# A change to a kernel

A Trainium2 kernel in raw Bass. Each change is traced through the code before it is run; then its result is given, and at the end why.

## The inputs

From the reference program:

~~~python
D_MODEL = 1024
BATCH = 1
SEQ = 1024
DEPTH = 1
DEC_BATCH = 8
DEC_SEQ = 1
PAST_LEN = 2048
PAGE_SIZE = 128
HEAD_DIM = 64
DIL_GROUPS = ((128, 1), (512, 4), (2048, 16))
N_GROUPS = 3
HEADS_PER_GROUP = 4
N_DIL_HEADS = N_GROUPS * HEADS_PER_GROUP
DIL_WIDTH = N_DIL_HEADS * HEAD_DIM
DIL_OUT = HEADS_PER_GROUP * HEAD_DIM
BLOCK = 128
POOL_WINDOWS = (2, 4, 8, 16)
POOL_GROUP = 128
POOL_WIDTH = POOL_GROUP * len(POOL_WINDOWS)
POOL_STATE = max(POOL_WINDOWS) - 1
MEM_LEN = 256
MEM_HEADS = 4
MEM_HEAD_DIM = 128
MEM_WIDTH = MEM_HEADS * MEM_HEAD_DIM
N_BUCKETS = 32
MAX_DISTANCE = 2048
D_FF = 2816
N_BRANCH = 3
IN_COLS = 3 * DIL_WIDTH + POOL_WIDTH + MEM_WIDTH + N_BRANCH * D_MODEL
EPS = 1e-6
NEG_INF = -1e30
kernel_name = "hybrid_dilated_pool_memory_decoder_step"
_drawn_inputs = setup_inputs
def setup_inputs(seed: int = 0) -> dict:
    key = jax.random.key(seed)
    ks = iter(jax.random.split(key, 40))
    f32 = jnp.float32
    def nrm(shape, scale):
        return jax.random.normal(next(ks), shape, f32) * scale
    def gain(shape):
        return 1.0 + nrm(shape, 0.1)
    D = D_MODEL
    inp = {}
    inp["x_prompt"] = nrm((BATCH, SEQ, D), 1.0)
    inp["x_sample"] = nrm((DEC_BATCH, DEC_SEQ, D), 1.0)
    for g, (win, dil) in enumerate(DIL_GROUPS):
        inp["cache_win%d_kv" % g] = nrm((DEPTH, DEC_BATCH, min(win, PAST_LEN), 2, HEADS_PER_GROUP, HEAD_DIM), 1.0)
    inp["state_pool"] = nrm((DEPTH, DEC_BATCH, POOL_STATE, POOL_WIDTH), 1.0)
    inp["cache_mem_kv"] = nrm((DEPTH, DEC_BATCH, MEM_LEN, 2, MEM_HEADS, MEM_HEAD_DIM), 1.0)
    inp["mem_prompt"] = nrm((BATCH, MEM_LEN, D), 1.0)
    inp["rel_bias"] = nrm((N_BUCKETS, N_DIL_HEADS), 0.5)
    inp["g_ffn1"] = gain((DEPTH, D))
    inp["w1_gate"] = nrm((DEPTH, D, D_FF), D ** -0.5)
    inp["w1_up"] = nrm((DEPTH, D, D_FF), D ** -0.5)
    inp["w1_down"] = nrm((DEPTH, D_FF, D), D_FF ** -0.5)
    inp["g_mix"] = gain((DEPTH, D))
    inp["w_in"] = nrm((DEPTH, D, IN_COLS), D ** -0.5)
    inp["w_pool"] = nrm((DEPTH, len(POOL_WINDOWS), POOL_GROUP, POOL_GROUP), POOL_GROUP ** -0.5)
    inp["pool_scale"] = gain((DEPTH, POOL_WIDTH))
    inp["g_mem"] = gain((DEPTH, D))
    inp["w_mem_kv"] = nrm((DEPTH, D, 2 * MEM_WIDTH), D ** -0.5)
    inp["w_oa"] = nrm((DEPTH, DIL_OUT, D), DIL_OUT ** -0.5)
    inp["w_ob"] = nrm((DEPTH, POOL_WIDTH, D), POOL_WIDTH ** -0.5)
    inp["w_oc"] = nrm((DEPTH, MEM_WIDTH, D), MEM_WIDTH ** -0.5)
    inp["w_out"] = nrm((DEPTH, D, D), D ** -0.5)
    inp["g_ffn2"] = gain((DEPTH, D))
    inp["w2_gate"] = nrm((DEPTH, D, D_FF), D ** -0.5)
    inp["w2_up"] = nrm((DEPTH, D, D_FF), D ** -0.5)
    inp["w2_down"] = nrm((DEPTH, D_FF, D), D_FF ** -0.5)
    inp["g_final"] = gain((D,))
    return inp
def setup_inputs(seed=0):
    import zlib
    import numpy as np
    out = dict(_drawn_inputs(seed))
    spreads = {}
    factors = {}
    for name, (base, spread) in spreads.items():
        noise = np.random.default_rng([zlib.crc32(name.encode()), seed]).standard_normal(out[name].shape)
        drawn = base * np.exp(spread * noise) if base else spread * noise
        out[name] = __import__('jax').numpy.asarray(drawn.astype(out[name].dtype))
    for name, factor in factors.items():
        out[name] = (out[name] * factor).astype(out[name].dtype)
    return out
~~~

## The kernel

This version passes the check below. Parts that the changes do not touch are left out, as marked.

~~~python
from contextlib import ExitStack
import math
import numpy as np
import concourse.bass as bass
from concourse import mybir
F32 = mybir.dt.float32
F32R = mybir.dt.float32r
ALU = mybir.AluOpType
ACT = mybir.ActivationFunctionType
AX_X = mybir.AxisListType.X
P = 128
D = 1024
SEQ = 1024
NS = 8
T = SEQ + NS
KD = D // P
CHUNKS = ((0, 352), (352, 352), (704, 328))
NCH = len(CHUNKS)
CH = CHUNKS[0][1]
TB = SEQ // P
F = 2816
EPS = 1e-6
G_FFN1, G_MIX, G_MEM, G_FFN2, G_FINAL = range(5)
GAIN_ROWS = 5 * KD
NPOOL = 4
class Count:
    def __init__(self, eng, sem, base=0):
        self.eng, self.sem, self.base, self.n = eng, sem, base, 0
    def then_wait(self, ins):
        self.n += 1
        ins.then_inc(self.sem, 1)
        self.eng.wait_ge(self.sem, self.base + self.n)
SEMS = []
def clear_semaphores(nc, keep=()):
    nc.clear_and_free_semaphores([sem for sem in SEMS if sem not in keep])
    SEMS[:] = keep
    nc.all_engine_barrier()
class Stage:
    def __init__(self, nc, name):
        self.nc, self.name, self.ctx = nc, name, ExitStack()
    def __enter__(self):
        return self
    def __exit__(self, *e):
        return self.ctx.__exit__(*e)
    def sbuf(self, name, shape, dt=F32):
        return self.ctx.enter_context(self.nc.sbuf_tensor(f"{self.name}_{name}", shape, dt))
    def sem(self, name):
# ... lines 48 to 55 stand in the diff
    return slice(0, CHUNKS[c][1])
class Stream:
    def __init__(self, nc, ctx):
        self.raw = ctx.enter_context(nc.sbuf_tensor("stream_raw", [P, KD, 2 * P], F32))
        self.high, self.low = ([ctx.enter_context(nc.sbuf_tensor(f"stream_{part}{t}", [P, KD, P], F32R))
                                for t in range(2)] for part in ("high", "low"))
        self.arrived = nc.alloc_semaphore("stream_arrived")
        self.rounded = nc.alloc_semaphore("stream_rounded")
        self.split = nc.alloc_semaphore("stream_split")
        self.base = 0
    def load(self, sp, n, w, col, i=None):
        if not isinstance(n, int) or n > 0:
            sp.wait_ge(self.split, 2 * n)
        first = col if i is None else col(i)
        sp.dma_start(self.raw[:, :, :], w[:, :, bass.ds(first, 2 * P)]).then_inc(self.arrived, 16)
    def load_all(self, sp, pairs, w, cols, then):
        with sp.Fori(1, pairs) as i:
            self.load(sp, self.base + i, w, cols, i)
        if then is not None:
            self.load(sp, self.base + pairs, *then)
    def split_high(self, act, n, t):
        act.wait_ge(self.arrived, 16 * (n + 1))
        act.activation(self.high[t][:, :, :], self.raw[:, :, t * P:(t + 1) * P], ACT.Copy).then_inc(self.rounded, 1)
    def split_low(self, dve, n, t):
        dve.wait_ge(self.rounded, n * 2 + (t + 1))
        dve.tensor_tensor(self.low[t][:, :, :], self.raw[:, :, t * P:(t + 1) * P], self.high[t][:, :, :].bitcast(F32),
                          ALU.subtract).then_inc(self.split, 1)
class Parts:
    def __init__(self, st, m, which):
        self.m, self.which = m, which
        self.high = st.sem("part_high")
        self.low = st.sem("part_low")
    def gain(self, k):
        return self.m.gain[:, self.which * KD + k:self.which * KD + k + 1]
    def scalar_high(self, act, k, c):
        act.activation(self.m.uh[:, k, chunk(c)], self.m.x[:, k, chunk(c)], ACT.Copy,
                       scale=self.gain(k)).then_inc(self.high, 1)
    def vector_low(self, dve, count, k, c):
        dve.wait_ge(self.high, count)
        dve.scalar_tensor_tensor(self.m.ul[:, k, chunk(c)], self.m.x[:, k, chunk(c)], self.gain(k),
                                 self.m.uh[:, k, chunk(c)].bitcast(F32), ALU.mult, ALU.subtract).then_inc(self.low, 1)
BIAS_BLOCK = 4
def load_tokens(nc, m, i, gains, first, early):
    with Stage(nc, "load") as st:
        tok = st.sbuf("tok", [P, TB + 1, D])
        junk = st.sbuf("junk", [P, 2, D])
        stat = st.sbuf("stat", [P, 3, TB + 1])
        diag = st.sbuf("diag", [P, 2, P])
        grow = st.sbuf("grow", [GAIN_ROWS + NPOOL, P])
        rel = st.sbuf("rel", [32, NG * HG])
        hot = st.sbuf("hot", [32, 2, NG, REACH + 1])
# ... lines 107 to 124 left out
        block = st.block()
# ... lines 126 to 288 left out
    def __init__(self, st, m, which, banks, sq=None, ssum=None):
# ... lines 290 to 341 left out
class Rights:
    SHAPE = (P, 2 * (len(ORDER) - 1), K2 * QW)
    def __init__(self, st, m, which, side="left"):
        self.m, self.which = m, which
        with m.nc.sbuf_tensor(f"{st.name}_rights_full", self.SHAPE, F32, side=side) as self.extra_full:
            pass
        self.space = ExitStack()
        self.extra = self.space.enter_context(m.nc.sbuf_tensor(f"{st.name}_rights", self.SHAPE, F32R, side=side))
# ... lines 350 to 460 left out
class Lefts:
    def __init__(self, st, m, w_gate, w_up, entry):
# ... lines 463 to 466 left out
        stream = [m.stream.high, m.stream.low]
# ... lines 468 to 473 left out
        self.base = m.raw_base
    def block(self, row, k_half):
        return self.m.stream.raw[:, k_half * K2:(k_half + 1) * K2, row * P:(row + 1) * P]
# ... lines 477 to 485 left out
    def arrived(self, engine, q):
        engine.wait_ge(self.m.raw_in, 16 * (self.base + q + 1))
# ... lines 488 to 513 left out
ROUNDS = (5, 3, 2, 1, 6, 7, 4)
# ... lines 515 to 594 left out
class Rounds:
    RING = 6
    STEPS = len(ROUNDS) * PAIRS
    GROUPS = 2 * HO
# ... lines 599 to 602 left out
    def __init__(self, st, m, pieces):
        self.m, self.pieces = m, pieces
        shape = [P, self.RING, WIDE]
        with m.nc.sbuf_tensor(f"{st.name}_left_raw", shape, F32) as self.left_raw:
# ... lines 607 to 610 left out
        with m.nc.sbuf_tensor(f"{st.name}_right_raw", shape, F32) as self.right_raw:
# ... lines 612 to 652 left out
        half, block = self.X_ORDER[n]
# ... lines 654 to 705 left out
        half, block = INTO[ROUNDS[r]]
# ... lines 707 to 714 left out
class Seam:
    BANKS = (3, 4, 5, 6)
    WHOLE = [(o, n, (0, 1)) for m_half, n in ((0, 0), (0, 1), (1, 1)) for o in range(m_half * HO, m_half * HO + HO)]
    FIRST = [(o, 0, (0,)) for o in range(HO, KD)]
# ... lines 719 to 737 left out
    def block(self, t, o, n, js):
        whole = t[:, o, :].rearrange("p (j n c) -> p j n c", j=2, n=2)
        return whole[:, js[0]:js[-1] + 1, n, :]
# ... lines 741 to 753 left out
        act.activation(self.block(self.m.uh, o, n, js), self.block(self.m.x, o, n, js), ACT.Copy, scale=self.gain(o)
                       ).then_inc(self.high, 1)
# ... lines 756 to 776 left out
    def tensor(self, pe, c):
        u, self.unit = self.unit, self.unit + 1
        before = len(self.WHOLE + self.FIRST)
        if u == 0:
            pe.wait_ge(self.low, before)
        if u == 1:
            pe.wait_ge(self.low, before + HO)
        if u == 1:
            pe.wait_ge(self.summed, before - 2)
# ... lines 786 to 826 left out
class Finish(Rounds):
# ... lines 828 to 939 left out
    def turn(self, pe, b, ks):
        before = self.GROUPS * (len(ROUNDS) - 1)
        for k in ks:
            late = k - HO + 1 if k >= HO else 0
            needed = before if b < 4 else before + HO if b < self.LATE else before + HO + late
# ... lines 945 to 1091 left out
def ffn(nc, m, name, which, w_gate, w_up, w_down, rest, next_norm, then, outputs=None, entry=None, block=None, early=None):
    with Stage(nc, name) as st:
# ... lines 1094 to 1118 left out
        stream = m.stream
# ... lines 1120 to 1127 left out
        def _(sp):
# ... lines 1129 to 1149 left out
            for q in range(SIDES):
# ... lines 1151 to 1157 left out
                elif then is not None:
                    sp.wait_ge(lefts.ready, ALL * SIDES)
                    stream.load(sp, stream.base, *then)
# ... lines 1161 to 1206 left out
        def _(act):
# ... lines 1208 to 1217 left out
            def after(q, j, n):
# ... lines 1219 to 1253 left out
            for q in range(SIDES):
                for j in range(2):
                    prepare = other_half if q == 0 and j == 0 else None
                    for n in range(ALL):
# ... lines 1258 to 1260 left out
                        after(q, j, n)
# ... lines 1262 to 1270 left out
            for s in range(2, down.STEPS):
                r, p = divmod(s, PAIRS)
                down.scalar(act, s)
                if then is not None and s in (6, 8):
                    act.wait_ge(product_done, done(SIDES - 1, 1, ALL - 1))
                    stream.split_high(act, stream.base, s // 2 - 3)
# ... lines 1277 to 1281 left out
        def _(dve):
# ... lines 1283 to 1286 left out
            def take(q, j, n):
# ... lines 1288 to 1337 left out
            for q in range(SIDES):
                for j in range(2):
                    prepare = other_half if q == 0 and j == 0 else None
                    for n in range(ALL):
                        if prepare and rest and n == 3:
                            dve.wait_ge(rest.norm.meaned, NCH)
                        take(q, j, n)
# ... lines 1345 to 1363 left out
            for s in range(3, down.STEPS):
                r, p = divmod(s, PAIRS)
                down.vector(dve, s)
                if then is not None and s in (6, 8):
                    stream.split_low(dve, stream.base, s // 2 - 3)
# ... lines 1369 to 1414 left out
GROUPS = ((128, 1), (512, 4), (2048, 16))
NG = len(GROUPS)
HG = 4
DH = 64
GW = HG * DH
QKV = NG * GW
NPOOL = 4
POOL_W = NPOOL * P
MH = 4
MEM = 256
MEM_W = MH * P
Z_COL = 3 * QKV
QM_COL = Z_COL + POOL_W
GATE_COL = QM_COL + MEM_W
NEG = -1e30
REACH = 128
RES = GW + 2 * HG
class Product:
    def __init__(self, st, m, w, cols, pairs, then, banks=2 * NCH):
        self.banks = banks
        self.m, self.w, self.cols, self.pairs, self.then = m, w, cols, pairs, then
        self.base = m.stream.base
        self.done = st.sem("product_done")
        self.taken = st.sem("product_taken")
    def load(self, sp):
        self.m.stream.load_all(sp, self.pairs, self.w, self.cols, self.then)
    def tensor_pair(self, pe, i, ready=None, after=None, rest=None, before=None):
        stream = self.m.stream
        for n in range(2 * NCH):
            t, c = divmod(n, NCH)
            if before is not None:
                before(n)
            if c == 0:
                pe.wait_ge(stream.split, (self.base + i) * 2 + (t + 1))
            if rest is not None:
                rest.tensor(pe, c)
            pe.wait_ge(self.taken, i * (2 * NCH) + (n + 1))
            for k in range(KD):
                if ready is not None and t == 0:
                    pe.wait_ge(ready[c], k + 1)
                last = product(pe, self.m.ps[:, n % self.banks, width(c)], stream.high[t][:, k, :], stream.low[t][:, k, :],
                               self.m.uh[:, k, chunk(c)], self.m.ul[:, k, chunk(c)], k == 0, k == KD - 1)
            last.then_inc(self.done, 1)
            if after is not None:
                after(n)
    def tensor(self, pe, rest=None):
        with pe.Fori(0, self.pairs) as i:
            self.tensor_pair(pe, i, rest=rest)
    def scalar_next(self, act, i, t):
        act.wait_ge(self.done, i * (2 * NCH) + (t + 1) * NCH)
        self.m.stream.split_high(act, self.base + i + 1, t)
    def scalar(self, act):
        with act.Fori(0, self.pairs) as i:
            for t in range(2):
# ... lines 1469 to 1482 stand in the diff
    def vector(self, dve, take, rest=None):
        self.vector_start(dve)
        if rest is not None:
            rest.vector(dve)
            rest.vector_inverts(dve, range(NCH))
        with dve.Fori(0, self.pairs) as i:
            self.vector_pair(dve, i, take)
    def tensor_with(self, pe, side, rest=None):
        for i in range(self.pairs):
            self.tensor_pair(pe, i, rest=rest, before=lambda n: side.tensor(pe, i * (2 * NCH) + n))
    def scalar_with(self, act, side):
        for i in range(self.pairs):
            for t in range(2):
                for c in range(NCH):
                    side.scalar(act, i * (2 * NCH) + t * NCH + c)
                self.scalar_next(act, i, t)
    def vector_with(self, dve, take, side):
        self.vector_start(dve)
        for i in range(self.pairs):
            self.vector_pair(dve, i, take, before=lambda n: side.vector(dve, i * (2 * NCH) + n))
    def tensor_beside(self, pe, beside, rest=None):
        for i in range(self.pairs):
            self.tensor_pair(pe, i, after=lambda n: beside(i * (2 * NCH) + n), rest=rest)
    def vector_beside(self, dve, take, beside):
        for i in range(self.pairs):
            self.vector_pair(dve, i, take, after=lambda n: beside(i * (2 * NCH) + n))
    def close(self):
        self.m.stream.base += self.pairs
def scaled(dve, m, c, out, src):
    return dve.tensor_tensor(out, src, m.rstd[:, chunk(c)], ALU.mult)
def blocks_of(g):
    in_residue = SEQ // GROUPS[g][1] // P
    return [(b, in_residue > 1 and b % in_residue != 0) for b in range(TB)]
class Space:
    def __init__(self, tensor, size):
        self.tensor, self.size, self.at = tensor, size, 0
    def tile(self, *shape):
        n = math.prod(shape)
        flat = self.tensor[:, self.at:self.at + n]
        self.at += n
        assert self.at <= self.size
        if len(shape) == 1:
            return flat
        if len(shape) == 2:
            return flat.rearrange("p (a b) -> p a b", a=shape[0])
        return flat.rearrange("p (a b c) -> p a b c", a=shape[0], b=shape[1])
FRONT_COLS = ([QM_COL + i * (2 * P) for i in range(MH // 2)] +
              [i * QKV + g * GW for g in range(NG) for i in range(3)] +
              [Z_COL + i * (2 * P) for i in range(NPOOL // 2)])
UNITS = 2 * NCH
PAIR_G = [MH // 2 + 3 * g for g in range(NG + 1)]
BESIDE_SIZE = 9220
OUTER_SIZE = KD * T
U_JOBS = UNITS * PAIR_G[0] + 1
U_GROUP = [UNITS * PAIR_G[g + 1] + 2 for g in range(NG)]
def front(nc, m, i, o, w_in, then, rest):
    with Stage(nc, "front") as st:
        beside = st.sbuf("beside", [P, BESIDE_SIZE])
        second, third = (Space(beside, BESIDE_SIZE) for _ in range(2))
        outer = Space(m.outer, OUTER_SIZE)
        q, kt, v = outer.tile(MH, T), outer.tile(MH, MEM), outer.tile(MEM // P, MEM_W)
        m.z = m.outer[:, 0:Z_SIZE].rearrange("p (k t) -> p k t", k=NPOOL)
        qkv_even = Space(m.x_flat, KD * T).tile(6, SEQ)
        qkv = [qkv_even, Space(m.outer, OUTER_SIZE).tile(6, SEQ), qkv_even]
        keys = MemoryKeys(st, m, kt, v)
        jobs = MemoryJobs(st, m, second, keys, q, kt, v, i["cache_mem_kv"])
        tiles = AttentionTiles(third)
        groups = []
        for g in range(NG):
            groups.append(Attention(st, m, g, qkv[g], tiles, o[f"new_win{g}_kv_prompt"], jobs,
                                    groups[-1] if groups else None))
        pairs = len(FRONT_COLS)
# ... lines 1555 to 1561 stand in the diff
            if i >= PAIR_G[NG]:
                k = (i - PAIR_G[NG]) * 2 + t
                return scaled(dve, m, c, m.z[:, k, PAD + CHUNKS[c][0]:PAD + CHUNKS[c][0] + CHUNKS[c][1]], src)
            g, part = divmod(i - PAIR_G[0], 3)
            return take_group(dve, m, g, part, t, c, qkv[g], src)
        def takes_start(dve, n):
            if n == UNITS * PAIR_G[0]:
                dve.wait_ge(keys.x_stored, 16)
            if n == UNITS * PAIR_G[1]:
                dve.wait_ge(jobs.prompt.stored, 16 * TB)
            if n == UNITS * PAIR_G[NG]:
                dve.memset(m.z[:, :, 0:PAD], 0.0)
        @block.sync
        def _(sp):
            for n in range(1, pairs):
                m.stream.load(sp, main.base + n, w_in, FRONT_COLS[n])
            m.stream.load(sp, main.base + pairs, *then)
        @block.tensor
        def _(pe):
            def sides(u):
                if u < U_JOBS:
                    keys.tensor(pe, u)
                if u >= U_JOBS:
                    jobs.tensor(pe, u - U_JOBS)
                for g in range(NG):
                    if u >= U_GROUP[g]:
                        groups[g].tensor(pe, u - U_GROUP[g])
            for n in range(pairs):
                main.tensor_pair(pe, n, rest=rest if n == 0 else None, before=lambda u: sides(n * UNITS + u))
        @block.scalar
        def _(act):
            rest.scalar(act)
            for n in range(pairs):
                for t in range(2):
                    for c in range(NCH):
                        u = n * UNITS + t * NCH + c
                        if u < U_JOBS:
                            keys.scalar(act, u)
                        if u >= U_JOBS:
                            jobs.scalar(act, u - U_JOBS)
# ... lines 1602 to 1608 stand in the diff
                if u >= U_JOBS:
                    jobs.vector(dve, u - U_JOBS)
                for g in range(NG):
                    if u >= U_GROUP[g]:
                        groups[g].vector(dve, u - U_GROUP[g])
                takes_start(dve, u)
            main.vector_start(dve)
            rest.vector(dve)
            def before(n, u):
                sides(n * UNITS + u)
# ... lines 1619 to 1625 stand in the diff
            jobs.gpsimd(gp, groups[0])
            for g in range(NG):
                groups[g].gpsimd(gp, groups[g + 1] if g + 1 < NG else None)
            for g in range(NG - 1):
                groups[g].stores_over(gp)
        main.close()
    return groups[NG - 1]
def take_group(dve, m, g, part, t, c, qkv, src):
    dil = GROUPS[g][1]
    n_l = (min(CHUNKS[c][0] + CHUNKS[c][1], SEQ) - CHUNKS[c][0]) // dil
    l0 = CHUNKS[c][0] // dil
    if c == NCH - 1:
        dve.tensor_tensor(m.s_qkv[:, part * (2 * NG) + (2 * g + t), :], src[:, SEQ - CHUNKS[c][0]:], m.rstd[:, SEQ:T],
                          ALU.mult)
    out = qkv[:, part * 2 + t, :].rearrange("p (r l) -> p r l", r=dil)[:, :, l0:l0 + n_l]
    by = m.rstd[:, CHUNKS[c][0]:CHUNKS[c][0] + n_l * dil]
    return dve.tensor_tensor(out, src[:, 0:n_l * dil].rearrange("p (l r) -> p r l", r=dil),
                             by.rearrange("p (l r) -> p r l", r=dil), ALU.mult)
class AttentionTiles:
    def __init__(self, space):
        self.kv = space.tile(Attention.RING, 2 * GW)
        self.bias = space.tile(HG, 2 * P)
        self.logit = space.tile(HG, 2 * P)
        self.prob = space.tile(HG, 2 * P)
        self.turned = space.tile(2, HG, P)
        self.neg = space.tile(HG)
        self.res = space.tile(Attention.RESULTS, RES)
        self.bias_raw = space.tile(HG, 2 * P)
class Attention:
    RING = 3
    RESULTS = 4
    def __init__(self, st, m, g, qkv, tiles, new_kv, jobs, prev):
        self.m, self.g, self.qkv, self.jobs, self.prev = m, g, qkv, jobs, prev
        self.dil = GROUPS[g][1]
        self.length = SEQ // self.dil
        self.blocks = blocks_of(g)
        self.pace = 2 if any(own for _, own in self.blocks) else 1
        self.parts = max(1, P // self.length)
        self.kv_bank = 7 if self.pace == 2 else 5
        self.kv_out = new_kv.rearrange("a n t c h d -> (a n t) (c h d)")
        self.kv, self.bias, self.logit, self.prob = tiles.kv, tiles.bias, tiles.logit, tiles.prob
        self.turned, self.neg, self.res, self.bias_raw = tiles.turned, tiles.neg, tiles.res, tiles.bias_raw
        self.bias_in = st.sem(f"g{g}_bias_in")
        self.bias_ready = st.sem(f"g{g}_bias_ready")
        self.kv_turned = st.sem(f"g{g}_kv_turned")
        self.kv_taken = st.sem(f"g{g}_kv_taken")
        self.scored = st.sem(f"g{g}_scored")
        self.logits = st.sem(f"g{g}_logits")
        self.maxed = st.sem(f"g{g}_maxed")
        self.negated = st.sem(f"g{g}_negated")
        self.exped = st.sem(f"g{g}_exped")
# ... lines 1677 to 1806 left out
    def stores_over(self, engine):
        for i in range(self.RING):
            self.kv_over(engine, i)
        for i in range(self.RESULTS):
            self.res_over(engine, i)
    def copy_keys(self, act, b):
# ... lines 1813 to 1815 left out
        before = b - self.RING
        if before >= 0:
            act.wait_ge(self.weighed, before + self.pace)
            if self.keeps[before]:
                act.wait_ge(self.kv_stored[b % self.RING],
                            16 * self.parts * sum(self.keeps[b % self.RING:before + 1:self.RING]))
# ... lines 1822 to 2099 left out
class SampleMemory:
# ... lines 2101 to 2103 left out
    ROUNDS, STRIP = 2, 32
# ... lines 2105 to 2290 left out
class Late:
    def __init__(self, st, m, high, low, sources):
# ... lines 2293 to 2296 left out
        self.before = [sum((SLOTS + 1) * kt for _, kt in BRANCHES[:j]) for j in range(len(BRANCHES))]
# ... lines 2298 to 2327 left out
    def vector(self, dve, j, q):
        kt = BRANCHES[j][1]
        for k in range(kt):
            dve.wait_ge(self.rounded, self.before[j] + q * kt + k + 1)
# ... lines 2332 to 2334 left out
    def ready(self, pe, j, c):
        q = next(q for q in range(SLOTS + 1) if self.columns(q).stop >= CHUNKS[c][0] + CHUNKS[c][1])
        pe.wait_ge(self.split, self.before[j] + (q + 1) * BRANCHES[j][1])
# ... lines 2338 to 2341 left out
def blend(nc, m, i, o, w_in, w_o, w_out, next_norm, then, attended, block):
    with Stage(nc, "blend") as st:
# ... lines 2344 to 2350 left out
        with nc.sbuf_tensor("blend_mix", [P, KD, T], F32, side="right") as mix:
            with nc.sbuf_tensor("blend_late_l", [P, most, T], F32R, side="right") as late_low:
                pass
        rights = Rights(st, m, next_norm, "right")
        pool = PoolCombine(st, m, Space(m.outer, OUTER_SIZE), i["state_pool"], i["w_pool"], o["new_pool_prompt"],
                           o["new_pool_sample"])
        samples = SampleAttention(st, nc, m, Space(m.outer, OUTER_SIZE), [i[f"cache_win{g}_kv"] for g in range(NG)],
                                  [o[f"new_win{g}_kv_sample"] for g in range(NG)], pool)
        late = Late(st, m, late_high, late_low, ((m.mem_out, m.s_mem, None, None),
                            (m.pool_out, m.s_pool, (pool.pool_stored, 16 * NPOOL), (pool.s_copied, 1)),
                            (m.att_out, m.s_att, (pool.att_stored, 16), (samples.att_taken, 4))))
        m.x = m.outer[:, :].rearrange("p (k t) -> p k t", k=KD)
        o_in = st.sem("o_in")
        o_high = st.sem("o_high")
        o_split = st.sem("o_split")
        gate_done = st.sem("gate_done")
        scaled_sem = st.sem("scaled")
        gated = st.sem("gated")
        o_done = st.sem("o_done")
        own = st.sem("own")
        mixed = st.sem("mixed")
        mix_high = st.sem("mix_high")
        mix_low = [st.sem(f"mix_low{c}") for c in range(NCH)]
        x_back = st.sem("x_back")
        out_in = [st.sem(f"out_in{t}") for t in range(2)]
        first_rows_in = st.sem("first_rows_in")
        lefts_rounded, lefts_ready = st.sem("lefts_rounded"), st.sem("lefts_ready")
        steps = len(BRANCHES) * BRANCH_STEPS
        pairs = steps // 2
        out_pairs = NCH * (KD // 2)
        out_units = NCH * KD
        proj = Product(st, m, w_out, None, out_pairs, then)
        proj.base += pairs
        norm = Norm(st, m, next_norm, (6, 7, 6), sq=gate[:, 0:2, :], ssum=spare)
        stream, base = m.stream, m.stream.base
        units = 2 * NCH
        def branch(s):
            return s // BRANCH_STEPS
        def sides(s, n):
            u = s * units + n
            jobs = []
            if U_POOL <= u < U_SAMPLE:
                jobs.append((pool, u - U_POOL))
            if u >= U_SAMPLE:
                jobs.append((samples, u - U_SAMPLE))
            return jobs
        def tile_of_x(n):
            return m.x[:, n % KD, chunk(n // KD)]
        @block.sync
        def _(sp):
            def load_o(p):
                j, n = divmod(p, BRANCH_STEPS // 2)
                if p:
                    sp.wait_ge(o_split, 2 * p)
# ... lines 2405 to 2410 stand in the diff
                if n == 1 and j:
                    late.load(sp, j, o_done)
                stream.load(sp, base + p, w_in, GATE_COL + BRANCHES[j][0] * D + n * 2 * P)
                load_o(p)
            stream.load(sp, proj.base, w_out, 0)
            for n in range(2, out_units):
                o, t = n % KD, n % 2
                sp.wait_ge(stream.split, 2 * proj.base + n - 1)
                sp.dma_start(stream.raw[:, :, t * P:(t + 1) * P], w_out[:, :, o * P:(o + 1) * P]).then_inc(out_in[t], 16)
            for t, landed in enumerate((first_rows_in, m.raw_in)):
                sp.wait_ge(stream.split, 2 * proj.base + out_units - 1 + t)
                sp.dma_start(stream.raw[:, :, t * P:(t + 1) * P], then[:, :, t * P:(t + 1) * P]).then_inc(landed, 16)
        @block.tensor
        def _(pe):
            def gate_units(s):
                t = s % 2
                pe.wait_ge(stream.split, base * 2 + s + 1)
                for c in range(NCH):
                    pe.wait_ge(mixed, NCH * s + c + 1)
                    for k in range(KD):
                        last = product(pe, m.ps[:, c, width(c)], stream.high[t][:, k, :], stream.low[t][:, k, :],
                                       m.uh[:, k, chunk(c)], m.ul[:, k, chunk(c)], k == 0, k == KD - 1)
                    last.then_inc(gate_done, 1)
                    for job, u in sides(s, c):
                        job.tensor(pe, u)
            def branch_units(s):
                t, j = s % 2, branch(s)
                kt = BRANCHES[j][1]
                pe.wait_ge(o_split, s + 1)
                for c in range(NCH):
                    if s % BRANCH_STEPS == 0:
                        late.ready(pe, j, c)
                    pe.wait_ge(scaled_sem, NCH * s + c + 1)
                    for k in range(kt):
                        last = product(pe, m.ps[:, c, width(c)], o_h[t][:, k, :], o_l[t][:, k, :],
                                       late.high[:, k, chunk(c)], late.low[:, k, chunk(c)], k == 0, k == kt - 1)
                    last.then_inc(o_done, 1)
                    for job, u in sides(s, NCH + c):
                        job.tensor(pe, u)
            for s in range(steps):
                gate_units(s)
                branch_units(s)
            pe.wait_ge(samples.att_taken, 4)
            for n in range(out_units):
                c, t = n // KD, n % 2
                if n < NCH:
                    pe.wait_ge(mixed, NCH * steps + n + 1)
                pe.wait_ge(stream.split, 2 * proj.base + n + 1)
                pe.wait_ge(proj.taken, n + 1)
                for k in range(KD):
                    if n % KD == 0:
                        pe.wait_ge(mix_low[c], k + 1)
                    last = product(pe, m.ps[:, n % proj.banks, width(c)], stream.high[t][:, k, :], stream.low[t][:, k, :],
                                   m.uh[:, k, chunk(c)], m.ul[:, k, chunk(c)], k == 0, k == KD - 1)
                last.then_inc(proj.done, 1)
                if c and n % KD == MEAN_UNIT:
                    norm.tensor_mean(pe, c - 1, c * KD)
        @block.scalar
        def _(act):
            def high(s):
                t, j = s % 2, branch(s)
                kt = BRANCHES[j][1]
                act.wait_ge(o_in, (s // 2 + 1) * 16)
                if s >= 2:
                    act.wait_ge(o_done, NCH * (s - 1))
                act.activation(o_h[t][:, 0:kt, :], raw_o[:, 0:kt, t * P:(t + 1) * P], ACT.Copy).then_inc(o_high, 1)
            def mix_parts(c, ks):
                for k in ks:
                    act.wait_ge(mixed, NCH * (steps - KD + k + 1) + c + 1)
                    act.activation(m.uh[:, k, chunk(c)], mix[:, k, chunk(c)], ACT.Copy).then_inc(mix_high, 1)
            def step(s):
                j, first, last = branch(s), s % BRANCH_STEPS == 0, s == steps - 1
                for c in range(NCH):
                    if first and c < 2:
                        for q in ((0, 1), (2, 3, SLOTS))[c]:
                            late.scalar(act, j, q, o_done)
                    act.wait_ge(scaled_sem, NCH * s + c + 1)
                    act.activation(gate[:, c, width(c)], gate[:, c, width(c)], ACT.Sigmoid).then_inc(gated, 1)
                    for job, u in sides(s, c):
                        job.scalar(act, u)
                    if last and c < 2:
                        mix_parts(c, range(KD - 1))
                if last:
                    mix_parts(0, (KD - 1,))
                    mix_parts(1, (KD - 1,))
                stream.split_high(act, base + s // 2 + 1, s % 2)
                for c in range(NCH):
                    for job, u in sides(s, NCH + c):
# ... lines 2499 to 2504 stand in the diff
            for s in range(steps):
                step(s)
            act.wait_ge(o_done, NCH * steps)
            prepare = rights.scalar_steps(act, 0)
            for n in range(out_units):
                c = n // KD
                if n + 2 < out_units:
                    t = n % 2
                    act.wait_ge(proj.done, n + 1)
                    act.wait_ge(out_in[t], 16 * (n // 2 + 1))
                    act.activation(stream.high[t][:, :, :], stream.raw[:, :, t * P:(t + 1) * P], ACT.Copy
                                   ).then_inc(stream.rounded, 1)
                act.wait_ge(proj.taken, proj.banks + n + 1)
                norm.scalar_square(act, n, n % 2, tile_of_x(n), c)
                if n == out_units - 2:
                    act.wait_ge(proj.done, n + 1)
                    act.wait_ge(first_rows_in, 16)
                    for k_half in range(2):
                        ks = slice(k_half * K2, (k_half + 1) * K2)
                        act.activation(stream.high[0][:, ks, :], stream.raw[:, ks, 0:P], ACT.Copy
                                       ).then_inc(lefts_rounded, 1)
                if n < KD:
                    mix_parts(NCH - 1, (n,))
                if c == 1 and n % KD == MEAN_UNIT or n == out_units - 1:
                    norm.scalar_root(act, c - 1)
                if n == RIGHTS_UNITS[0]:
                    for part in mix_low:
                        act.wait_ge(part, KD)
                if n in RIGHTS_UNITS:
                    next(prepare)
        @block.vector
        def _(dve):
            order = Count(dve, own)
            def low(s):
                t, kt = s % 2, BRANCHES[branch(s)][1]
                dve.wait_ge(o_high, s + 1)
                dve.tensor_tensor(o_l[t][:, 0:kt, :], raw_o[:, 0:kt, t * P:(t + 1) * P], o_h[t][:, 0:kt, :].bitcast(F32),
                                  ALU.subtract).then_inc(o_split, 1)
            def mix_parts(c, ks, count):
                for n, k in enumerate(ks):
                    dve.wait_ge(mix_high, count + n + 1)
                    dve.tensor_tensor(m.ul[:, k, chunk(c)], mix[:, k, chunk(c)], m.uh[:, k, chunk(c)].bitcast(F32),
                                      ALU.subtract).then_inc(mix_low[c], 1)
            def scale(s, c):
                dve.wait_ge(gate_done, NCH * s + c + 1)
                dve.wait_ge(mixed, NCH * s + c + 1)
                scaled(dve, m, c, gate[:, c, width(c)], m.ps[:, c, width(c)]).then_inc(scaled_sem, 1)
            def blend_in(s, c):
                dve.wait_ge(o_done, NCH * s + c + 1)
                dve.wait_ge(gated, NCH * s + c + 1)
                g, proj_c, out = gate[:, c, width(c)], m.ps[:, c, width(c)], mix[:, s % KD, chunk(c)]
                if branch(s) == 0:
                    dve.tensor_tensor(out, g, proj_c, ALU.mult).then_inc(mixed, 1)
                else:
                    order.then_wait(dve.tensor_tensor(g, g, proj_c, ALU.mult))
                    dve.tensor_tensor(out, out, g, ALU.add).then_inc(mixed, 1)
            def step(s):
                j, first, last = branch(s), s % BRANCH_STEPS == 0, s == steps - 1
                for c in range(NCH):
                    if first and c < 2:
                        for q in ((0, 1), (2, 3, SLOTS))[c]:
                            late.vector(dve, j, q)
                    scale(s, c)
                    for job, u in sides(s, c):
                        job.vector(dve, u)
                    if last and c < 2:
                        mix_parts(c, range(KD - 1), c * (KD - 1))
                if s == 0:
                    attended.stores_over(dve)
                for c in range(NCH):
                    blend_in(s, c)
                    for job, u in sides(s, NCH + c):
                        job.vector(dve, u)
                if last:
                    mix_parts(0, (KD - 1,), 2 * (KD - 1))
                    mix_parts(1, (KD - 1,), 2 * (KD - 1) + 1)
                stream.split_low(dve, base + s // 2 + 1, s % 2)
                if s + 2 < steps:
# ... lines 2583 to 2588 stand in the diff
                step(s)
            dve.wait_ge(x_back, 16)
            prepare = rights.vector_steps(dve, 0)
            for n in range(out_units):
                c = n // KD
                x = tile_of_x(n)
                dve.wait_ge(proj.done, n + 1)
                dve.tensor_tensor(x, x, m.ps[:, n % proj.banks, width(c)], ALU.add).then_inc(proj.taken, 1)
                if n + 2 < out_units:
                    stream.split_low(dve, proj.base + n // 2 + 1, n % 2)
                if n == out_units - 2:
                    for k_half in range(2):
                        ks = slice(k_half * K2, (k_half + 1) * K2)
                        dve.wait_ge(lefts_rounded, k_half + 1)
                        dve.tensor_tensor(stream.low[0][:, ks, :], stream.raw[:, ks, 0:P],
                                          stream.high[0][:, ks, :].bitcast(F32), ALU.subtract).then_inc(lefts_ready, 1)
                if n < KD:
                    mix_parts(NCH - 1, (n,), 2 * KD + n)
                if c == 1 and n % KD == MEAN_UNIT or n == out_units - 1:
                    norm.vector_invert(dve, c - 1)
                if n in (RIGHTS_UNITS[0], RIGHTS_UNITS[HALF_KNOWN]):
                    dve.wait_ge(proj.taken, proj.banks + n + 1)
                if n in RIGHTS_UNITS:
                    next(prepare)
        @block.gpsimd
        def _(gp):
            pool.gpsimd(gp, attended)
            samples.gpsimd(gp)
            gp.dma_start(m.x, m.x_kept).then_inc(x_back, 16)
            gp.wait_ge(o_split, steps)
            norm.pool_clear(gp)
            for n in range(out_units):
                norm.add(gp, n, n % 2, n // KD)
        stream.base += pairs
        proj.close()
    return Rest(norm.parts, NCH, norm, NCH - 1), Entry(proj, out_units, rights, first_rows_in, lefts_rounded, lefts_ready)
class Entry:
    LEFTS_MADE = 2
    def __init__(self, proj, units, rights, first_rows_in, lefts_rounded, lefts_ready):
        self.proj, self.units, self.rights = proj, units, rights
        self.first_rows_in, self.lefts_rounded, self.lefts_ready = first_rows_in, lefts_rounded, lefts_ready
    def product_over(self, engine, n):
        engine.wait_ge(self.proj.done, n + 1)
    def banks_free(self, pe, banks):
        last = max(n for n in range(self.units) if n % self.proj.banks in banks)
        pe.wait_ge(self.proj.taken, self.proj.banks + last + 1)
POOL_WINDOWS = (2, 4, 8, 16)
HIST = 15
PAD = 16
Z_SIZE = NPOOL * (PAD + T)
SUM_SIZE = 2 * (PAD + SEQ)
PART_SIZE = TB * NG * RES
class PoolCombine:
# ... lines 2642 to 2646 left out
    def __init__(self, st, m, space, state_pool, w_pool, new_pool_prompt, new_pool_sample):
# ... lines 2648 to 2653 left out
        self.attended = arena[:, 0:2 * SEQ].rearrange("p (k t) -> p k t", k=2)
        self.whole = self.part[:, :, 0, 0:GW]
# ... lines 2656 to 2684 left out
        self.order = None
# ... lines 2686 to 2689 left out
    def gpsimd(self, gp, attended):
# ... lines 2691 to 2702 left out
        attended.stores_over(gp)
        gp.dma_start(self.part, self.m.group_out.rearrange("(b p) g c -> p b g c", p=P)).then_inc(self.part_in, 16)
        gp.wait_ge(self.att_copied, 4)
        gp.dma_start(self.m.att_out, self.attended).then_inc(self.att_stored, 16)
# ... lines 2707 to 2735 left out
    def scalar(self, act, u):
# ... lines 2737 to 2750 left out
        if u == self.U_TURN + 1:
            act.wait_ge(self.att_turned, 4)
            for n in range(4):
                k, half = divmod(n, 2)
                act.activation(self.attended[:, k, half * 512:(half + 1) * 512], m.ps[:, 3 + n, :],
                               ACT.Copy).then_inc(self.att_copied, 1)
    def finish_group(self, dve, k, src):
        z, order, window = self.z, self.order, POOL_WINDOWS[k]
# ... lines 2759 to 2805 left out
        order, top = self.order, self.top
# ... lines 2807 to 2813 left out
        order, part, fall, den = self.order, self.part, self.fall, self.den
# ... lines 2815 to 2823 left out
class SampleAttention:
# ... lines 2825 to 2829 left out
    ROUNDS, STRIP = 2, 32
# ... lines 2831 to 2875 left out
        self.order = None
# ... lines 2877 to 3037 left out
        m, order = self.m, self.order
# ... lines 3039 to 3051 left out
def decoder_step(nc, i, o):
# ... lines 3053 to 3055 left out
    with ExitStack() as ctx:
        def sb(name, shape, dt=F32):
            return ctx.enter_context(nc.sbuf_tensor(name, shape, dt))
        with nc.sbuf_tensor("uh_full", [P, KD, T], F32) as m.uh_full:
            pass
        m.uh = sb("uh", [P, KD, T], F32R)
        with nc.sbuf_tensor("ul_full", [P, KD, T], F32) as m.ul_full:
# ... lines 3063 to 3076 left out
        m.stream = Stream(nc, ctx)
        m.raw_in, m.raw_base = nc.alloc_semaphore("raw_in"), 0
        m.ps = ctx.enter_context(nc.psum_tensor("ps", [P, 8, 512], F32))
# ... lines 3080 to 3095 left out
        outer_space = ctx.enter_context(ExitStack())
        with nc.sbuf_tensor("x", [P, KD * T], F32) as m.x_flat:
# ... lines 3098 to 3103 left out
            m.outer = outer_space.enter_context(nc.sbuf_tensor("outer", [P, OUTER_SIZE], F32, side="right"))
            attended = front(nc, m, i, o, w_in, (w_in, GATE_COL + 2 * D), rest)
        clear_semaphores(nc, attended.kv_stored + attended.res_stored)
        with nc.Block() as block:
            rest, entry = blend(nc, m, i, o, w_in, w_o, w_out, G_FFN2, w_gate2[:, :, 0:2 * P], attended, block)
# ... lines 3109 to 3147 left out
~~~

## The check

Each version is built for the chip and then run in the instruction-level simulator with its race detector on. The run must end, and the outputs must be finite and agree with the reference within bounds. A version can fail by a data race, a semaphore race, a deadlock, NaN or inf, wrong values, a read of memory that it has not written, or a refusal by the build. The simulator fills memory that was never written with NaN and refuses most reads of bytes that still belong to an earlier tile.

## Change 1, to the kernel above

~~~diff
--- before.py
+++ after.py
@@ -48,8 +48,8 @@
         sem = self.nc.alloc_semaphore(f"{self.name}_{name}")
         SEMS.append(sem)
         return sem
-    def block(self):
-        return self.ctx.enter_context(self.nc.Block())
+    def block(self, drain_pool=True):
+        return self.ctx.enter_context(self.nc.Block(no_gpsimd_drain=not drain_pool))
 def chunk(c):
     return slice(CHUNKS[c][0], CHUNKS[c][0] + CHUNKS[c][1])
 def width(c):
@@ -1469,14 +1469,14 @@
                 self.scalar_next(act, i, t)
     def vector_start(self, dve):
         dve.sem_inc(self.taken, self.banks)
-    def vector_pair(self, dve, i, take, after=None, before=None, more=True):
+    def vector_pair(self, dve, i, take, after=None, before=None, splits=2):
         for n in range(2 * NCH):
             t, c = divmod(n, NCH)
             if before is not None:
                 before(n)
             dve.wait_ge(self.done, i * (2 * NCH) + (n + 1))
             take(dve, i, t, c, self.m.ps[:, n % self.banks, width(c)]).then_inc(self.taken, 1)
-            if c == NCH - 1 and more:
+            if c == NCH - 1 and t < splits:
                 self.m.stream.split_low(dve, self.base + i + 1, t)
             if after is not None:
                 after(n)
@@ -1555,7 +1555,7 @@
         main = Product(st, m, w_in, None, pairs, then, banks=NCH)
         keys.queries_taken = (main.taken, main.banks + UNITS * PAIR_G[0])
         rest.front_space(st)
-        block = st.block()
+        block = st.block(drain_pool=False)
         def take(dve, i, t, c, src):
             if i < PAIR_G[0]:
                 return scaled(dve, m, c, q[:, i * 2 + t, chunk(c)], src)
@@ -1602,7 +1602,8 @@
                         for g in range(NG):
                             if u >= U_GROUP[g]:
                                 groups[g].scalar(act, u - U_GROUP[g])
-                    main.scalar_next(act, n, t)
+                    if n < pairs - 1 or t == 0:
+                        main.scalar_next(act, n, t)
         @block.vector
         def _(dve):
             def sides(u):
@@ -1619,7 +1620,7 @@
                 if n == 0:
                     rest.vector_before(dve, u)
             for n in range(pairs):
-                main.vector_pair(dve, n, take, before=lambda u: before(n, u))
+                main.vector_pair(dve, n, take, before=lambda u: before(n, u), splits=2 if n < pairs - 1 else 1)
         @block.gpsimd
         def _(gp):
             keys.gpsimd(gp)
@@ -2405,6 +2406,7 @@
                 sp.dma_start(raw_o[:, 0:BRANCHES[j][1], :], w_o[BRANCHES[j][0]][:, :, n * 2 * P:(n + 1) * 2 * P]
                              ).then_inc(o_in, 16)
             load_o(0)
+            attended.stores_over(sp)
             late.load(sp, 0, o_done)
             for p in range(1, pairs):
                 j, n = divmod(p, BRANCH_STEPS // 2)
@@ -2499,6 +2501,7 @@
                         job.scalar(act, u)
                 if s + 2 < steps:
                     high(s + 2)
+            stream.split_high(act, base, 1)
             for t in range(2):
                 high(t)
             attended.stores_over(act)
@@ -2583,6 +2586,7 @@
                     low(s + 2)
             dve.sem_inc(mixed, NCH)
             proj.vector_start(dve)
+            stream.split_low(dve, base, 1)
             for t in range(2):
                 low(t)
             for s in range(steps):
~~~

### Trace

1. The hunks, in order.
- `Stage.block` gains `drain_pool=True`, passed as `no_gpsimd_drain=not drain_pool`.
- `vector_pair` replaces `more=True` by `splits=2`. The guard on `stream.split_low` becomes `t < splits`. Touches `stream.low` and semaphores `rounded`, `split`.
- `front` opens its block with `drain_pool=False`. Touches the end of the Pool queue.
- `front` ACT calls `main.scalar_next` for the last pair only at t = 0. Touches `stream.high[1]`, `rounded`.
- `front` DVE passes `splits=1` for the last pair. Touches `stream.low[1]`, `split`.
- `blend` SP gets `attended.stores_over(sp)` between `load_o(0)` and `late.load(sp, 0, o_done)`. Touches the kept `kv_stored` and `res_stored`.
- `blend` ACT gets `stream.split_high(act, base, 1)` before its first `high(t)`.
- `blend` DVE gets `stream.split_low(dve, base, 1)` before its first `low(t)`.

2. `block` default. `drain_pool=True` gives `no_gpsimd_drain=False`. Callers such as `load_tokens`, with `block = st.block()`, ask for the drain. Closed for them, given that False is the builder's ordinary setting, which the printed lines do not state.

3. `vector_pair` callers. Printed ones are `vector`, `vector_with`, `vector_beside` and `front`; none passes `more`. With splits=2, t is 0 or 1, so `t < 2` always holds and both splits are made as before. A caller in left-out lines using `more=` cannot be judged.

4. Pair numbers in `front`. `FRONT_COLS` has 2 + 9 + 2 = 13 entries, so pairs = 13. Let B = `main.base`.
- n = 0: ACT waits `done >= 3`, splits (B+1, 0), then `done >= 6`, splits (B+1, 1). DVE follows at c = 2 of each t. `rounded` reaches 2(B+1)+2, and `split` the same.
- n = 6: splits (B+7, 0) and (B+7, 1), unchanged.
- n = 12: ACT condition `n < pairs - 1 or t == 0` gives t = 0 only. DVE with splits=1 gives t = 0 only. Both make (B+13, 0).
At block end `rounded = split = 2(B+13)+1`. The two engines agree, so DVE does not wait for a rounding that never comes.

5. Does something in `front` need the thirteenth second half? SP's last load is `m.stream.load(sp, main.base + pairs, *then)`, waiting `split >= 2(B+13)`. That value is reached by the t = 1 split of n = 11, so the load goes out. PE at n = 12, t = 1 waits `split >= (B+12)*2 + 2 = 2(B+13)`, also reached. No wait in `front` wants 2(B+13)+2. Closed.

6. The same counts in `blend`. `main.close()` adds 13 to `stream.base`, so `base` = B+13. `Stream` allocates its three semaphores with `nc.alloc_semaphore`, not through `st.sem`; only the latter appends to `SEMS`. `clear_semaphores` therefore leaves them alone. ACT waits `arrived >= 16(base+1)`, already met since t = 0 in `front` waited for it, then writes `high[1]` and raises `rounded` to 2·base+2. DVE waits `rounded >= base*2 + 2`, exactly that, and raises `split` to 2·base+2.

7. Does the delayed half meet its readers? PE at s = 0 waits `split >= 2*base + 1`, which is `high[0]`/`low[0]`, ready from `front`. At s = 1 it waits 2·base+2, the new DVE increment. SP's next overwrite of `raw` is `stream.load(sp, base + 1, ...)`, which waits `split >= 2(base+1)`, the same increment. ACT has finished reading `raw` by then, because DVE waited on its rounding. Closed on both the read and the overwrite.

8. Are old readers of `high[1]` and `low[1]` finished when `blend` writes? The last PE products of t = 1, n = 12 raise `done`, DVE waits for `done >= 78` before its last take. The `front` block then ends, and `clear_semaphores` adds `nc.all_engine_barrier()`. A semaphore on the matmul fires at completion, as the Trainium skill's PSUM page says for engine-attached updates. DVE orders them before the barrier, which still stands. Closed.

9. Could the new position form a cycle? ACT's first instruction needs only `arrived`, already full. DVE's first wait needs only ACT's first instruction. Later, `step(0)` splits (base+1, 0) and needs `rounded >= 2(base+1)+1`. Increments come in order (base,1), (base+1,0), (base+1,1), so totals line up. PE at s = 1 needs nothing from ACT behind `stores_over` for this split. No cycle.

10. The missing Pool drain. What could still be running on Pool's behalf after `front`? Pool runs `keys.gpsimd`, `jobs.gpsimd`, three `groups[g].gpsimd`, then `stores_over(gp)` for g = 0 and 1. Group 2's stores stay open and read `tiles.kv` (words 0 to 1535) and `tiles.res` (words 5636 to 6691) of `beside`. Their semaphores survive through `keep`. The DMA page says that only the full completion count means landed data, so the safe order must come from those semaphores.

11. Who writes that space in `blend`?
- ACT: `high(t)` stands after `attended.stores_over(act)`. The new `split_high` stands before it but writes only `stream.high[1]`, allocated in the outer context, disjoint from `beside`.
- DVE: its new split writes `stream.low[1]`, outside too. `low(t)` waits `o_high >= t+1`, raised by ACT after its `stores_over`, so every later DVE write such as `scale` into `gate` follows the stores.
- PE writes PSUM only.
- Pool: `pool.gpsimd` does `attended.stores_over(gp)` before reading `group_out`; the lines before it are left out.
- SP: `late.load` is now behind `attended.stores_over(sp)`. `load_o(0)` is ahead of it and writes `raw_o`. Would that land on `tiles.kv`? The allocation of `raw_o` is in left-out lines 2344 to 2350, so its address cannot be formed. This place remains open.

12. Can the SP wait hang? The group 2 stores are issued by Pool inside `front` and their counts are kept. ACT, DVE and Pool already wait for the same totals. SP adds a fourth waiter that increments nothing. It ends once the stores land. Closed.

13. Semaphores cleared after `front`: could a Pool DMA still be counting into one? Groups 0 and 1 are waited for by Pool, `keys.x_stored` and `jobs.prompt.stored` (16·TB) by DVE in `takes_start`, group 2's stores are kept. Other semaphores of `jobs` are in left-out lines. The same DVE wait on `prompt.stored` looks like the order for `m.mem_out`, read by the j = 0 `late.load`, whose own wait entry is `None`; the store itself is not printed.

14. Weighing. The split handover agrees to the unit on `arrived`, `rounded` and `split`, and no cycle arises. The riskiest new access is an SP write into the old `beside` space while undrained group 2 stores read it. `attended.stores_over(sp)` orders all of them except `load_o(0)`, whose placement is not printed. The forecast is a pass, with a data race at `raw_o`, or an unseen Pool semaphore, as the remaining danger.

Verdict before the run: it passes the check (chance of passing: 68 in 100).

### Result

The version passed the check. It also gave the right result on a Trainium2 chip.

## Why change 1 passed

A near version failed with a data race:

~~~text
RaceCondition: Single-core race (core 0)
WRITE(blend_late_l) without proper synchronization with prior op READ(front_beside) that updates front_g2_kv_stored0 to 80, but this WRITE only waited on front_g2_kv_stored0 >= 64. Both are SDMA packets (numbered per (queue, engine) ring, over the whole run, in the order their producers registered them): prior is packets on SWDGE queue 0 (qPoolDynamic) engines 0,1,2,3,4,5,6,7,8,9,10,11,12,13,14,15 (#96 on engine 0); current is packets on HWDGE queue of SP (qSPDynamicHW) engines 0,1,2,3,4,5,6,7,8,9,10,11,12,13,14,15 (#302 on engine 0): different DMA queues, and nothing but a waited semaphore or [cut]
[cut]
~~~

From that version to this one:

~~~diff
--- before.py
+++ after.py
@@ -2407,4 +2407,5 @@
                              ).then_inc(o_in, 16)
             load_o(0)
+            attended.stores_over(sp)
             late.load(sp, 0, o_done)
             for p in range(1, pairs):
~~~

The place most exposed is SP's write of `blend_late_l` into space that `front` used. With `st.block(drain_pool=False)`, group 2's stores, issued from the Pool queue, can still be reading `front_beside` when `blend` starts; their semaphores survive through `clear_semaphores(nc, attended.kv_stored + attended.res_stored)`. ACT has `attended.stores_over(act)` after its new split and its first two `high(t)`, before `step(0)`; DVE has `attended.stores_over(dve)` in `step(0)`, before its first `blend_in`. The writes of `high(t)`, `low(t)` and the first `scale` are not behind a `stores_over` of their own engine; the checker reported nothing there, and the addresses of their tiles are not printed. SP had no such wait in the near version. `attended.stores_over(sp)` before `late.load(sp, 0, o_done)` supplies it.

The near version lacks only that line. Its message names a WRITE of `blend_late_l` from SP's queue against a READ of `front_beside` that brings `front_g2_kv_stored0` to 80, while the write had waited only for 64. That the writer is `late.load` is likely, since its body is not printed. The rule comes from the DMA skill page: different queues are not ordered, and only the full completion count shows that a DMA has finished.

The postponed half split also holds. `front` ends with `split` at 2·base+1 in `blend`'s terms; the DVE split raises it to 2·base+2, which `gate_units(1)` and `stream.load(sp, base + 1, ...)` require. `load_o(0)` stays ahead of the new wait; the checker reported nothing there, though the address of `raw_o` is not printed.

The trace in hindsight. The forecast was right. Steps 10 and 11 decided it: group 2's stores stay open after `front`, and `late.load` now stands behind `attended.stores_over(sp)`. Steps 4 to 7 recount correctly: 13 pairs, `split` 2(B+13)+1 at block end, 2·base+2 after the DVE split. Step 10's word ranges also recount: kv 3·512 = 1536; res starts at 5636 and holds 4·264 = 1056 words, to 6691. Step 11 is false on ACT and DVE: in the code `high(t)` for t = 0 and 1 stands before `attended.stores_over(act)`, so `o_high` does not order `low(t)` or the first `scale` behind the stores. That did not change the verdict. Steps 2 and 3 assumed a builder default and no unseen caller with `more=`; step 11 left the place of `raw_o` open; step 13 guessed at the memory store and at Pool's other semaphores. The pass settles these for the checker, and the chip run gave the right result.

To carry over. When a block's end no longer drains Pool, list the DMAs issued from Pool that are still open and check that every engine whose next writes, its own DMAs included, reuse their memory is first ordered behind their full completion counts, by its own wait or through the semaphore of an engine that has waited for them.
